# A change to a kernel

A Trainium2 kernel in raw Bass. Each change is traced through the code before it is run; then its result is given, and at the end why.

## The inputs

From the reference program:

~~~python
D_MODEL = 1024
BATCH = 1
SEQ = 512
DEPTH = 1
ATT_HEADS = 8
ATT_HEAD_DIM = 64
ATT_WIDTH = ATT_HEADS * ATT_HEAD_DIM
ROPE_FRACTION_DIV = 4
ATT_ROPE_DIM = ATT_HEAD_DIM // ROPE_FRACTION_DIV
ROPE_THETA = 500000.0
IDX_HEADS = 4
IDX_DIM = 64
IDX_ROPE_DIM = IDX_DIM // ROPE_FRACTION_DIV
TOPK_MAX = 256
Q_BLOCK = 128
RET_HEADS = 4
RET_QK_DIM = 64
RET_V_DIM = 128
RET_QK_WIDTH = RET_HEADS * RET_QK_DIM
RET_V_WIDTH = RET_HEADS * RET_V_DIM
RET_CHUNK = 128
RET_THETA = 10000.0
MIX_WIDTH = ATT_WIDTH + RET_V_WIDTH
SPLITS = (ATT_WIDTH, ATT_WIDTH, ATT_WIDTH, ATT_WIDTH,
          IDX_HEADS * IDX_DIM, IDX_DIM, IDX_HEADS,
          RET_QK_WIDTH, RET_QK_WIDTH, RET_V_WIDTH, RET_V_WIDTH)
IN_WIDTH = 4 * ATT_WIDTH + IDX_HEADS * IDX_DIM + IDX_DIM + IDX_HEADS + 2 * RET_QK_WIDTH + 2 * RET_V_WIDTH
EPS = 1e-6
kernel_name = "hymba_dsa_retention_gated_layer"
_drawn_inputs = setup_inputs
def setup_inputs(seed: int = 0) -> dict:
    key = jax.random.key(seed)
    kx, kg, kin, kout, kf = jax.random.split(key, 5)
    x = jax.random.normal(kx, (BATCH, SEQ, D_MODEL), jnp.float32)
    norm_gain = 1.0 + 0.02 * jax.random.normal(kg, (DEPTH, D_MODEL), jnp.float32)
    w_in = jax.random.normal(kin, (DEPTH, D_MODEL, IN_WIDTH), jnp.float32) * (D_MODEL ** -0.5)
    w_out = jax.random.normal(kout, (DEPTH, MIX_WIDTH, D_MODEL), jnp.float32) * (MIX_WIDTH ** -0.5)
    final_gain = 1.0 + 0.02 * jax.random.normal(kf, (D_MODEL,), jnp.float32)
    return {"x": x, "norm_gain": norm_gain, "w_in": w_in, "w_out": w_out, "final_gain": final_gain}
def setup_inputs(seed=0):
    import zlib
    import numpy as np
    out = dict(_drawn_inputs(seed))
    spreads = {}
    factors = {'norm_gain': 2.987, 'final_gain': 2.874}
    for name, (base, spread) in spreads.items():
        noise = np.random.default_rng([zlib.crc32(name.encode()), seed]).standard_normal(out[name].shape)
        drawn = base * np.exp(spread * noise) if base else spread * noise
        out[name] = __import__('jax').numpy.asarray(drawn.astype(out[name].dtype))
    for name, factor in factors.items():
        out[name] = (out[name] * factor).astype(out[name].dtype)
    return out
~~~

## The kernel

This version passes the check below. Parts that the changes do not touch are left out, as marked.

~~~python
from contextlib import ExitStack
import numpy as np
import concourse.bass as bass
from concourse import mybir
F32 = mybir.dt.float32
F32R = mybir.dt.float32r
ALU = mybir.AluOpType
ACT = mybir.ActivationFunctionType
P = 128
SEQ, D_MODEL = 512, 1024
MT = SEQ // P
KT = D_MODEL // P
HEADS, HD = 8, 64
ATT_W = HEADS * HD
IDX_HEADS, IDX_DIM = 4, 64
ROPE_HALF = HD // 4 // 2
ROPE_THETA = 500000.0
TOPK = min(256, SEQ // 4)
RH, RQK, RV = 4, 64, 128
# ... lines 20 to 24 left out
NEVER = -2e38
IDX_W = IDX_HEADS * IDX_DIM + IDX_DIM + IDX_HEADS
BASE = 4 * ATT_W
CHUNKS = [("idx", BASE, IDX_W), ("q", 0, ATT_W), ("k", ATT_W, ATT_W), ("v", 2 * ATT_W, ATT_W),
          ("ret_qk", BASE + IDX_W, 2 * RH * RQK),
          ("ret_v", BASE + IDX_W + 2 * RH * RQK, RH * RV),
          ("att_gate", 3 * ATT_W, ATT_W),
          ("ret_gate", BASE + IDX_W + 2 * RH * RQK + RH * RV, RH * RV)]
NCH = len(CHUNKS)
CW = 512
OUT_CH = D_MODEL // CW
KH = KT // 2
KQ = 2
QS = KT // KQ
UNITS = QS * (NCH + OUT_CH)
RAW, RING = 3, 6
GROUPS = NCH * MT
OUT_PIECES = [(m, n * CW, CW) for n in range(OUT_CH) for m in range(MT)]
OUT_PIECES[-1:] = [(MT - 1, D_MODEL - CW + w, CW // 2) for w in (0, CW // 2)]
# ... lines 44 to 50 stand in the diff
VISITS = [(b, (2 * i, 2 * i + 1), ATT0 + PAIRS * b + 2 * i + 1) for b in range(2) for i in range(PAIRS // 2)]
VISITS += [(b, (p,), ATT0 + PAIRS * b + p) for b in range(2, MT) for p in range(PAIRS)]
NV = len(VISITS)
VISIT_AT = {slot: v for v, (_, _, slot) in enumerate(VISITS)}
HEADS_TO = [sum(2 * len(pairs) for _, pairs, _ in VISITS[:v]) for v in range(NV + 1)]
JOINED = 6
VALUES_AT = {}
for v, (_, _, slot) in enumerate(VISITS):
    VALUES_AT.setdefault(slot + (3 if v >= JOINED and v % 2 == 0 else 2), []).append(v)
VISITS_TO = [sum(block < b for block, _, _ in VISITS) for b in range(MT + 1)]
RET0 = MT * C_AG
STASHED = 2
TOPK0 = 6
ROUNDS = TOPK // 8
WARM_UP = 9
BY_K = 2
APART = QS + RAW
TAB_WIDTHS = [("att_cos", MT * ROPE_HALF), ("att_sin", MT * 2 * ROPE_HALF),
              ("ret_cos", MT * RET_HALF), ("ret_sin", MT * 2 * RET_HALF), ("decay", RH * P),
# ... lines 70 to 75 left out
IDX_ROW = 6 * IDX_DIM + IDX_HEADS
NORM = KT
FIRST_ROW = SEQ + IDX_W
def tables():
# ... lines 80 to 83 left out
    def rope(half, theta):
# ... lines 85 to 87 left out
        s = np.sin(ang).reshape(MT, P, half).transpose(1, 0, 2)
# ... lines 89 to 104 left out
def key_tables():
# ... lines 106 to 109 left out
    for x, sign in ((0, -2.0), (1, 2.0)):
        t[0, :, x * ROPE_HALF:(x + 1) * ROPE_HALF] = 2.0 * np.cos(ang)
        t[1, :, x * ROPE_HALF:(x + 1) * ROPE_HALF] = sign * np.sin(ang)
    return np.ascontiguousarray(t.reshape(2, P, SEQ).transpose(1, 0, 2).reshape(P, 2 * SEQ))
def first_chunk(x, norm_gain, w_in):
    x = x[0].reshape(SEQ, KT, P).transpose(2, 1, 0)
    w = w_in[0][:, BASE:BASE + IDX_W].reshape(KT, P, IDX_W).transpose(1, 0, 2)
    both = np.concatenate([x, w], axis=2).reshape(P, KT * FIRST_ROW)
    return np.concatenate([norm_gain[0].reshape(KT, P).T, both], axis=1)
def unit_source(u, w_in, w_out):
    c = u // QS
    if c < NCH:
        _, c0, w = CHUNKS[c]
        src = w_in[0]
    else:
        c0, w, src = CW * (c - NCH), CW, w_out[0]
    k0 = KQ * (u % QS)
    return src[k0 * P:(k0 + KQ) * P, c0:c0 + w].rearrange("(k p) c -> p k c", p=P), w
def splits_at(slot):
    u = QS * (slot // MT + 1)
    units = {0: [u], 1: [u + 1], 3: [u + 2, u + 3]}
    return [x for x in units.get(slot % MT, []) if x < UNITS]
# ... lines 132 to 138 stand in the diff
def visit_heads(v):
    b, pairs, _ = VISITS[v]
    return [(2 * p + hh, hh, slice(i * CW // 2, i * CW // 2 + (b + 1) * P)) for hh in range(2) for i, p in enumerate(pairs)]
def heads_through(v, hh):
    return HEADS_TO[v] + (hh + 1) * len(VISITS[v][1])
# ... lines 144 to 150 stand in the diff
    c = g // MT
    if g < 0 or g >= GROUPS or c not in (0, C_RQK):
        return None
    return g if c == 0 else g - 3 * MT
def hymba_layer(nc, x, w_in, w_out, final_gain, table, first, key_table, out):
    with ExitStack() as ctx:
        def sb(name, shape, dt=F32):
            return ctx.enter_context(nc.sbuf_tensor(name, shape, dt))
        def sem(name):
            return ctx.enter_context(nc.semaphore(name))
        tab = sb("tab", [P, TAB_W])
        ident_t = sb("ident_t", [P, P])
        ident = ident_t[:, :]
        xT_hi = sb("xT_hi", [P, KT, SEQ], F32R)
        xT_lo = sb("xT_lo", [P, KT, SEQ], F32R)
        w_raw = sb("w_raw", [P, RAW, KQ * CW])
        w_hi = sb("w_hi", [P, RING, KQ * CW], F32R)
        w_lo = sb("w_lo", [P, RING, KQ * CW], F32R)
        with nc.sbuf_tensor("k_stack", [P, HEADS, SEQ], F32R) as k_stack:
            pass
        x_h = sb("x_h", [P, MT, D_MODEL])
        h_out = x_h
# ... lines 173 to 175 left out
        q_hl = sb("q_hl", [P, HEADS, P], F32R)
        q_lh = sb("q_lh", [P, HEADS, P], F32R)
        with nc.sbuf_tensor("idx_stack", [P, IDX_HEADS + 2, SEQ], F32R) as idx_stack:
            idx_q, idx_kh, idx_kl = idx_stack[:, 0:IDX_HEADS, :], idx_stack[:, IDX_HEADS, :], idx_stack[:, IDX_HEADS + 1, :]
        retT = sb("retT", [P, 6, SEQ])
        qrT, krT, qxT = retT[:, 0:2, :], retT[:, 2:4, :], retT[:, 4:6, :]
        v_att = sb("v_att", [P, MT, ATT_W])
        v_ret = sb("v_ret", [P, MT, RH * RV])
        kz = sb("kz", [P, MT - 1, RH * RQK])
        zt = sb("zt", [P, 2, CW])
        keys = [None] + [sb(f"keys{b}", [P, (b + 1) * P]) for b in range(1, MT)]
        keys_turned = keys[2][0:IDX_DIM, 0:P]
        top8 = sb("top8", [P, 8])
        work = sb("work", [P, 4, SEQ])
        prob_odd = sb("prob_odd", [P, 2, SEQ])
        probs = [work[:, 0:2, :], prob_odd[:, :, :]]
        probT = [work[:, 2 + hh, :].rearrange("p (j t) -> p j t", j=MT) for hh in range(2)]
        probT_odd = [qT[:, :, (2 + hh) * P:(3 + hh) * P] for hh in range(2)]
        def prob_turned(v):
# ... lines 195 to 201 stand in the diff
        first_k = [first_in[k // KH][:, lo:lo + FIRST_ROW]
                   for k in range(KT) for lo in [(NORM if k < KH else 0) + (k % KH) * FIRST_ROW]]
        xT_raw = [t[:, 0:SEQ] for t in first_k]
        x_rows = [v_ret[:, 0:2, :], v_ret[:, 2:4, :], v_att[:, 0:2, :], v_att[:, 2:4, :]]
        x_rows = [t.rearrange("p a c -> p (a c)") for t in x_rows]
        th = sb("th", [P, CW])
        tmp = sb("tmp", [P, CW])
        rope_a, rope_b = th, tmp
        st_sb = sb("st_sb", [P, RH * P])
        q_pad = sb("q_pad", [P, 2, 2, P])
        half_rstd_row = sb("half_rstd_row", [P, SEQ])
        state = zt[:, :, :].rearrange("p n (a e) -> p n a e", a=2)
        small = sb("small", [P, 104])
        squares = [half.rearrange("p a c -> p (a c)") for half in (work[:, 0:2, :], work[:, 2:4, :])]
        ssq, rstd, half_rstd = small[:, 8:12], small[:, 12:16], small[:, 16:20]
        row_max = small[:, 0:4]
        neg_max = small[:, 4:8]
        den = small[:, 24:40].rearrange("p (b h) -> p b h", b=2)
        rden = small[:, 40:48].rearrange("p (s h) -> p s h", s=2)
# ... lines 221 to 223 left out
        x_again = retT[:, 0:4, :]
        fgain = retT[:, 4:6, :].rearrange("p a c -> p (a c)")
# ... lines 226 to 228 left out
        def sems(names):
            return [sem(n) for n in names.split()]
        tab_early_in, tab_in, fgain_in, left_stored, right_stored = sems(
            "tab_early_in tab_in fgain_in left_stored right_stored")
        first_in_k = [sem(f"first_in_k{k}") for k in range(KQ * BY_K)]
        rows_in = [sem(f"rows_in{m}") for m in range(MT)]
        first_unit_in = [None] * BY_K + [sem(f"first_unit_in{u}") for u in range(BY_K, QS)]
        apart_in = sem("apart_in")
        raw_in = [sem(f"raw_in{i}") for i in range(RAW)]
        again_in = [sem(f"again_in{i}") for i in range(4)]
        warm_up_zero, ident_zero, ident_done, warmed, minus_half_done = sems(
            "warm_up_zero ident_zero ident_done warmed minus_half_done")
        xhi_done, xlo_done = sems("xhi_done xlo_done")
        keys_out, keys_back = sems("keys_out keys_back")
        whi_first = [sem(f"whi_first{u}") for u in range(BY_K)]
        wlo_first = [sem(f"wlo_first{u}") for u in range(BY_K)]
        sq_act, sq_dve, rstd_done, hrstd_done = sems("sq_act sq_dve rstd_done hrstd_done")
        whi_done, wlo_done, w_used, proj_done, z_done, z_scaled = sems(
            "whi_done wlo_done w_used proj_done z_done z_scaled")
        rope_step, rope_done, rope_dve_step, rope_dve_done, t_done, t_evac, kz_done, qx_done = sems("rope_step rope_done rope_dve_step rope_dve_done t_done t_evac kz_done qx_done")
        idx_lo_done, idx_mm, relu_done, score_step, round_step, mask_done = sems(
            "idx_lo_done idx_mm relu_done score_step round_step mask_done")
        key_table_in, key_table_done, swapped_in, swapped_zeroed, turned_sined, turned_cosed, turned_roped, khi_done = sems(
            "key_table_in key_table_done swapped_in swapped_zeroed turned_sined turned_cosed turned_roped khi_done")
        klo_done, q_hi_done, q_rest_done, q_lo_done, qk_done, max_done, negmax_done, exp_done = sems(
            "klo_done q_hi_done q_rest_done q_lo_done qk_done max_done negmax_done exp_done")
        rden_done, p_scaled = sems("rden_done p_scaled")
        pt_done, pt_evac, pv_done, y_stashed, att_mixed = sems(
            "pt_done pt_evac pv_done y_stashed att_mixed")
        tanh_done, rgate_done, az_done, agate_done = sems("tanh_done rgate_done az_done agate_done")
        rstd_spread, rstd_turned, rstd_row_done = sems("rstd_spread rstd_turned rstd_row_done")
        q_pad_zeroed, q_padded, idx_z_zeroed = sems("q_pad_zeroed q_padded idx_z_zeroed")
        state_zeroed, st_mm, st_evac, kv_mm, state_step = sems("state_zeroed st_mm st_evac kv_mm state_step")
        ret_mm, ret_sq, ret_step, y_ret_psum, ret_mixed = sems("ret_mm ret_sq ret_step y_ret_psum ret_mixed")
        mixT_mm, att_hi_done, att_lo_done, ret_hi_done, ret_lo_done = sems(
            "mixT_mm att_hi_done att_lo_done ret_hi_done ret_lo_done")
        h_part, h_added, h_gained, h_sq, h_step, left_ready, right_ready, h_sq_last = sems(
            "h_part h_added h_gained h_sq h_step left_ready right_ready h_sq_last")
        def T(name):
            lo, hi = TAB[name]
            return tab[:, lo:hi]
        def z_bank(g):
            return bank[g] if g < MT else proj_ps[g % 2]
        def idx_t_ps(m):
            return bank[(4, 5, 6, 3)[m]]
        def ring_slot(u):
            i = u - QS - (u > APART)
            return i % RAW, i // RAW + 1
        def raw_unit(u):
            w = unit_source(u, w_in, w_out)[1]
            if u < QS:
# ... lines 280 to 288 left out
        def index_rope(pair, a, b):
            ms, heads = slice(2 * pair, 2 * pair + 2), IDX_HEADS + 2
# ... lines 291 to 293 left out
            sin = T("att_sin").rearrange("p (m h d) -> p m h d", m=MT, h=1)[:, ms, :, :].broadcast_to([P, 2, heads, 2 * ROPE_HALF])
            return ta, tb, z, cos, sin
# ... lines 296 to 301 left out
        def _(sp):
            def load_unit(u):
                if u > APART:
                    sp.wait_ge(wlo_done, u - RAW + (u > APART + RAW))
# ... lines 306 to 313 left out
            for u in range(BY_K, QS):
# ... lines 315 to 318 left out
            load_unit(QS)
            load_unit(QS + 1)
            load_unit(QS + 2)
            load_unit(QS + 3)
# ... lines 323 to 332 left out
            for u in range(2 * QS, UNITS - 1):
                load_unit(u)
                if u == APART + RAW:
                    sp.wait_ge(wlo_done, APART + 1)
                    sp.dma_start(prob_odd[:, :, :].rearrange("p a t -> p (a t)"), key_table).then_inc(key_table_in, 16)
# ... lines 338 to 351 left out
        def _(pe):
# ... lines 353 to 355 left out
            def first_products(u, kk):
# ... lines 357 to 365 left out
                pe.wait_ge(xlo_done, k + 1)
# ... lines 367 to 371 left out
                else:
                    pe.wait_ge(wlo_done, u + 1)
# ... lines 374 to 377 left out
            def first_tile_keys(u):
                t, keys_of = slice(0, P), slice(IDX_HEADS * IDX_DIM, (IDX_HEADS + 1) * IDX_DIM)
                for w, xT in ((w_hi, xT_hi), (w_lo, xT_hi), (w_hi, xT_lo)):
                    for kk in range(KQ):
                        mm = pe.matmul(z_bank(0)[0:IDX_DIM, 0:P], split_unit(w, u)[:, kk, keys_of], xT[:, KQ * u + kk, t],
                                       start=u == 0 and kk == 0 and w is w_hi and xT is xT_hi,
                                       stop=u == QS - 1 and kk == KQ - 1 and xT is xT_lo)
                mm.then_inc(w_used if u < QS - 1 else proj_done, 1)
# ... lines 386 to 389 left out
            def last_products(u, m):
                o, t = z_bank(m)[:, 0:IDX_W], slice(m * P, (m + 1) * P)
                for kk in range(KQ):
# ... lines 393 to 395 left out
                    mm = pe.matmul(o, xT_lo[:, k, t], split_unit(w_hi, u)[:, kk, :], start=False, stop=k == KT - 1)
                mm.then_inc(proj_done, 1)
            def proj(g, q):
# ... lines 399 to 403 left out
                u = QS * c + q
# ... lines 405 to 418 left out
                pe.wait_ge(wlo_done, u + 1)
# ... lines 420 to 422 left out
                for kk in range(KQ):
                    k = KQ * q + kk
                    xh, xl = (t[:, k, m * P:(m + 1) * P] for t in (xT_hi, xT_lo))
                    first, last = k == 0, k == KT - 1
                    if c in (C_Q, C_K, C_AG):
# ... lines 428 to 435 left out
                if q == QS - 1:
# ... lines 437 to 459 left out
            def index_logits(b):
                pe.wait_ge(idx_lo_done, b + 1)
                for h in range(IDX_HEADS):
                    n = IDX_HEADS * (b - 1) + h
                    if n >= IDX_HEADS:
                        pe.wait_ge(relu_done, n - IDX_HEADS + 1)
                    else:
                        pe.wait_ge(z_done, MT)
                    if b == 1 and h == IDX_HEADS - 1:
# ... lines 469 to 471 left out
                    pe.matmul(o, q, idx_kl[:, 0:cols(b)], start=False, stop=True).then_inc(idx_mm, 1)
# ... lines 473 to 506 left out
            def scores(v):
# ... lines 508 to 511 left out
                for h, hh, k in visit_heads(v):
                    if v == 0:
                        pe.wait_ge(relu_done, IDX_HEADS * (MT - 1))
# ... lines 515 to 528 left out
            def ret_kv(n):
                pe.wait_ge(st_evac, n + 1)
                pe.wait_ge(kz_done, n + 1)
                for h in range(RH):
                    r = 64 * (h % 2)
                    mm = pe.matmul(mid_ps[r:r + 64, (h // 2) * RV:(h // 2 + 1) * RV],
                                   kz[:, n, h * RQK:(h + 1) * RQK], v_ret[:, n, h * RV:(h + 1) * RV],
                                   start=True, stop=True)
                mm.then_inc(kv_mm, 1)
            def ret_out(n):
                pe.wait_ge(st_evac, n + 1)
                pe.wait_ge(state_step, RH * min(n + 1, MT - 1))
                for p in range(2):
# ... lines 542 to 544 left out
                    for h in (2 * p, 2 * p + 1):
                        mm = pe.matmul(mid_ps[:, h * RV:(h + 1) * RV], st_sb[:, h * P:(h + 1) * P],
                                       v_ret[:, n, h * RV:(h + 1) * RV], start=(n == 0), stop=(n == 0 or h % 2 == 1))
# ... lines 548 to 557 left out
            for u in range(QS - 1):
# ... lines 559 to 563 left out
            first_tile_keys(QS - 2)
            pe.wait_ge(xlo_done, KT)
            pe.wait_ge(wlo_done, QS)
            first_tile_keys(QS - 1)
            for m in range(1, MT):
                last_products(QS - 1, m)
                if m == 2:
                    turn_keys()
            for g in range(MT, GROUPS + OUT_GROUPS):
# ... lines 573 to 583 left out
                if g == MT * C_Q + 2:
# ... lines 585 to 607 left out
        def _(act):
            def split_hi(u):
                if u == APART:
                    act.wait_ge(apart_in, 16)
                elif u >= QS:
                    act.wait_ge(raw_in[ring_slot(u)[0]], 16 * ring_slot(u)[1])
                if u >= RING:
                    c, q = (u - RING) // QS, (u - RING) % QS
                    if q == QS - 1:
                        act.wait_ge(proj_done, MT * (c + 1))
                    else:
                        act.wait_ge(w_used, (QS - 1) * c + q + 1)
# ... lines 620 to 638 left out
            for u in range(BY_K, QS):
# ... lines 640 to 643 left out
            def project_out(g):
# ... lines 645 to 657 left out
                if c == C_K and m % 2 == 0:
# ... lines 659 to 668 left out
                elif c == C_Q:
                    act.activation(qT[:, m, :], src[:, :], ACT.Copy).then_inc(z_done, 1)
                elif c == C_K:
# ... lines 672 to 674 left out
                    act.activation(keys_raw[:, m, :], src[:, :], ACT.Copy).then_inc(z_done, 1)
                elif c in (C_V, C_RV):
                    if c == C_RV and m == 0:
                        act.wait_ge(klo_done, 4)
                    dst = (v_att if c == C_V else v_ret)[:, m, :]
# ... lines 680 to 686 left out
                    else:
                        act.wait_ge(rope_done, 2 * MT)
                    if i < MT:
                        act.wait_ge(az_done, i + 1)
                        act.activation(th[:, :], attT[:, i, :], ACT.Tanh).then_inc(tanh_done, 1)
                    else:
                        act.activation(th[:, :], src[:, :], ACT.Tanh, scale=half_rstd[:, m:m + 1]).then_inc(tanh_done, 1)
            def transposed_out(g):
                i = transposed(g)
                if i is None:
                    return
                c, m = g // MT, g % MT
                t = slice(m * P, (m + 1) * P)
                act.wait_ge(t_done, i + 1)
                if c == 0:
                    ps = idx_t_ps(m)
                    for hh in range(2 if m else 0):
                        act.activation(idx_q[0:64, hh::2, t], ps[64 * hh:64 * hh + 64, 0:2 * P].rearrange(
                            "p (a t) -> p a t", a=2), ACT.Copy)
# ... lines 706 to 727 stand in the diff
                    act.activation(k_stack[0:64, hh + 4 * half:hh + 4 * half + 3:2, :],
                                   keys_raw[64 * hh:64 * hh + 64, 2 * half:2 * half + 2, :], ACT.Copy).then_inc(khi_done, 1)
            def relus(b):
                for h in range(IDX_HEADS):
                    n = IDX_HEADS * (b - 1) + h
                    act.wait_ge(idx_mm, n + 1)
                    if b >= 2:
                        act.wait_ge(score_step, 5 * (b - 2) + h + 1)
                    act.activation(work[:, h, 0:cols(b)], idx_ps[h][:, 0:cols(b)], ACT.Relu).then_inc(relu_done, 1)
            def round_q(b, dst, r, hh):
                return act.activation(dst[r:r + 64, hh::2, :], qT[64 * hh:64 * hh + 64, :, b * P:(b + 1) * P], ACT.Copy)
            def block_q_hi(b):
                if b:
                    act.wait_ge(qk_done, HEADS * b)
                else:
                    act.wait_ge(turned_roped, 1)
                round_q(b, q_hl, 0, 0)
                round_q(b, q_lh, 64, 1).then_inc(q_hi_done, 1)
# ... lines 746 to 798 left out
            def ret_hi(m):
                act.wait_ge(proj_done, GROUPS - MT + m + 1)
                act.wait_ge(mixT_mm, m + 1)
                act.activation(xT_hi[:, KH:KT, m * P:(m + 1) * P], trans_ps[1][:, :].rearrange("p (k t) -> p k t", k=KH),
# ... lines 803 to 806 left out
            split_hi(QS)
            split_hi(QS + 1)
            act.wait_ge(proj_done, 1)
            act.activation(keys_turned, z_bank(0)[0:IDX_DIM, 0:P], ACT.Copy).then_inc(keys_out, 1)
            split_hi(QS + 2)
            project_out(0)
            project_out(1)
            split_hi(QS + 3)
            project_out(2)
            project_out(3)
            square_x(0)
            square_x(2)
            square_x(3)
            for g in range(MT, GROUPS + OUT_GROUPS):
                if 0 <= g - (GROUPS - 2) < MT - 1:
                    att_hi(g - (GROUPS - 2))
                if 0 <= g - (GROUPS - 1) < MT:
                    ret_hi(g - (GROUPS - 1))
                for u in splits_at(g):
                    split_hi(u)
                if g == MT + 1:
                    transposed_out(0)
                    transposed_out(1)
                if g >= MT + 2:
                    transposed_out(g - 2)
                if MT + 2 <= g <= 2 * MT:
                    relus(g - MT - 1)
                if g == MT * C_Q + 2:
# ... lines 835 to 842 stand in the diff
                    transposed_out(2)
                    transposed_out(3)
                next_block = block_split_at(g)
                if next_block is not None:
                    block_q_hi(next_block)
                if g in VISIT_AT:
                    exps(VISIT_AT[g])
                if next_block is not None:
                    block_q_rest(next_block)
                if g - 1 in VISIT_AT:
                    probT_out(VISIT_AT[g - 1])
                if RET0 <= g < RET0 + 2 * MT and (g - RET0) % 2 == 1:
                    ret_squares((g - RET0) // 2)
                for b in range(STASHED):
                    if VISIT_AT.get(g - 2) == VISITS_TO[b + 1] - 1:
                        stash_y(b)
                if g in VISIT_AT:
                    scale_probs(VISIT_AT[g])
                if g - (GROUPS - 2) == MT - 1:
# ... lines 862 to 883 left out
        def _(pool):
            step = 0
            def xi_times_q(m):
                t = slice(m * P, (m + 1) * P)
                pool.wait_ge(t_evac, MT + m + 1)
                pool.tensor_tensor(qxT[:, :, t], qrT[:, :, t], T("xi").rearrange("p (a t) -> p a t", a=2),
                                   ALU.mult).then_inc(qx_done, 1)
# ... lines 891 to 895 left out
            def rsqrt(out, ms, eps_at, done, count, more=None):
                n = ms.shape[1]
                if more is None:
                    pool.tensor_scalar(eps_at, ms, EPS, None, ALU.add).then_inc(done, 1)
                else:
                    pool.tensor_scalar(eps_at, ms, more, EPS, ALU.add, ALU.add).then_inc(done, 1)
                pool.wait_ge(done, count + 1)
                pool.tensor_tensor(out, eps_at, minus_half[:, 0:n], ALU.pow).then_inc(done, 1)
                pool.wait_ge(done, count + 2)
# ... lines 905 to 907 left out
                               pattern=[[-1, P]], channel_multiplier=1).then_inc(ident_done, 1)
            pool.memset(q_pad[:, :, :, :], 0.0).then_inc(q_pad_zeroed, 1)
            pool.memset(idx_z[:, 0, 0:IDX_HEADS * IDX_DIM], 0.0).then_inc(idx_z_zeroed, 1)
            pool.memset(minus_half, -0.5).then_inc(minus_half_done, 1)
            pool.wait_ge(minus_half_done, 1)
            def x_rstd(pair):
                pool.wait_ge(sq_act, 2 * pair + 1)
                pool.wait_ge(sq_dve, 1)
                c = slice(2 * pair, 2 * pair + 2)
                rsqrt(rstd[:, c], ssq[:, c], ms_eps[:, c], rstd_done, 2 * pair)
                pool.tensor_scalar(half_rstd[:, c], rstd[:, c], 0.5, None, ALU.mult).then_inc(hrstd_done, 1)
            ta, tb, z, cos, sin = index_rope(0, rope_a, rope_b)
            pool.wait_ge(tab_early_in, 16)
            pool.wait_ge(z_done, 2)
            for x in range(2):
                here, there = rope_halves(x)
                chain(pool.tensor_tensor(ta[:, :, :, here], z[:, :, :, here], cos, ALU.mult))
                last = chain(pool.tensor_tensor(tb[:, :, :, here], z[:, :, :, there], sin[:, :, :, here], ALU.mult))
            pool.wait_ge(rope_step, last)
# ... lines 927 to 932 stand in the diff
                "p (m t) -> p m t", t=1).broadcast_to([P, MT, P])).then_inc(rstd_spread, 1)
            def scale_tables():
                pool.wait_ge(key_table_in, 16)
                pool.wait_ge(rstd_row_done, 1)
# ... lines 937 to 952 stand in the diff
            for g in range(MT, GROUPS):
                i = transposed(g)
                if i is None:
                    continue
                c, m = g // MT, g % MT
                ret = c == C_RQK
                heads = 8
                half = RET_HALF if ret else ROPE_HALF
                z4 = zt[:, g % 2, 0:heads * HD].rearrange("p (h d) -> p h d", h=heads)
                z = z4[:, :, 0:2 * half].rearrange("p h (s e) -> p h s e", s=2)
                ta = rope_a[:, 0:heads * 2 * half].rearrange("p (h s e) -> p h s e", h=heads, s=2)
                tb = rope_b[:, 0:heads * 2 * half].rearrange("p (h s e) -> p h s e", h=heads, s=2)
                cos = T("ret_cos" if ret else "att_cos")[:, m * half:(m + 1) * half]
                sin = T("ret_sin" if ret else "att_sin")[:, 2 * m * half:2 * (m + 1) * half]
                cos = cos.rearrange("p (h e) -> p h e", h=1).broadcast_to([P, heads, half])
                sin = sin.rearrange("p (h s e) -> p h s e", h=1, s=2)
                if ret:
                    pool.wait_ge(tab_in, 16)
                zg = g + 1
                pool.wait_ge(z_done, zg)
                pool.wait_ge(rope_done, i)
                for s in range(2):
                    if i == 2 * MT - 1 and s:
                        pool.wait_ge(q_lo_done, 2)
                    chain(pool.tensor_tensor(ta[:, :, s, :], z[:, :, s, :], cos, ALU.mult))
                    last = chain(pool.tensor_tensor(tb[:, :, s, :], z[:, :, 1 - s, :],
                                                    sin[:, :, s, :].broadcast_to([P, heads, half]), ALU.mult))
                pool.wait_ge(rope_step, last)
                add = pool.tensor_tensor(z, ta, tb, ALU.add)
                add.then_inc(rope_done, 1)
                if m < MT - 1:
                    pool.wait_ge(rope_done, i + 1)
                    pool.tensor_tensor(kz[:, m, :].rearrange("p (h d) -> p h d", h=RH), z4[:, RH:2 * RH, :],
                                       T("zeta").rearrange("p (h d) -> p h d", d=1).broadcast_to([P, RH, RQK]),
                                       ALU.mult).then_inc(kz_done, 1)
# ... lines 988 to 1005 left out
            for n in range(MT):
# ... lines 1007 to 1012 left out
                pool.tensor_scalar(rcoef, ret_r, half_rstd[:, n:n + 1], None, ALU.mult).then_inc(ret_step, 1)
                pool.wait_ge(ret_step, 3 * n + 3)
            for m in range(MT):
# ... lines 1016 to 1020 left out
                pool.tensor_scalar(out_ms1[:, m:m + 1], left, right, EPS, ALU.add, ALU.add).then_inc(h_part, 1)
# ... lines 1022 to 1025 left out
        def _(dve):
            def split_lo(u):
                dve.wait_ge(whi_done, u + 1)
                dve.tensor_tensor(split_unit(w_lo, u), raw_unit(u), split_unit(w_hi, u).bitcast(F32),
                                  ALU.subtract).then_inc(wlo_done, 1)
            dve.memset(th[:, 0:P], 0.0).then_inc(warm_up_zero, 1)
            def x_lo(k):
                dve.wait_ge(xhi_done, k + 1)
                dve.scalar_tensor_tensor(out=xT_lo[:, k, :], in0=xT_raw[k], scalar=gain[:, k:k + 1],
                                         in1=xT_hi[:, k, :].bitcast(F32), op0=ALU.mult,
                                         op1=ALU.subtract).then_inc(xlo_done, 1)
            def square_x(m):
                dve.wait_ge(rows_in[m], 16)
                dve.tensor_tensor_reduce(out=squares[1], in0=x_rows[m], in1=x_rows[m], scale=1.0 / D_MODEL,
                                         scalar=0.0, op0=ALU.mult, op1=ALU.add, accum_out=ssq[:, m:m + 1]).then_inc(sq_dve, 1)
            def scale_z(m):
                dve.wait_ge(z_done, m + 1)
                dve.wait_ge(hrstd_done, m // 2 + 1)
                z = idx_z[:, m, :] if m else idx_z[:, 0, IDX_HEADS * IDX_DIM:6 * IDX_DIM]
                dve.tensor_scalar(z, z, rstd[:, m:m + 1], None, ALU.mult).then_inc(z_scaled, 1)
            def first_lo(u, kk):
# ... lines 1047 to 1050 left out
                dve.tensor_tensor(split_unit(w_lo, u)[:, kk, :], raw_unit(u)[:, kk, :],
                                  split_unit(w_hi, u)[:, kk, :].bitcast(F32), ALU.subtract).then_inc(wlo_done if kk else wlo_first[u], 1)
# ... lines 1053 to 1057 left out
            for u in range(BY_K, QS):
# ... lines 1059 to 1061 left out
            split_lo(QS)
            split_lo(QS + 1)
            split_lo(QS + 2)
            split_lo(QS + 3)
            square_x(1)
            ta, tb, z, cos, sin = index_rope(1, st_sb[:, 0:CW // 2], st_sb[:, CW // 2:CW])
            dve.wait_ge(tab_early_in, 16)
            dve.wait_ge(z_done, MT)
            for x in range(2):
                here, there = rope_halves(x)
                dve.tensor_tensor(ta[:, :, :, here], z[:, :, :, here], cos, ALU.mult).then_inc(rope_dve_step, 1)
                dve.tensor_tensor(tb[:, :, :, here], z[:, :, :, there], sin[:, :, :, here], ALU.mult).then_inc(rope_dve_step, 1)
            dve.wait_ge(rope_dve_step, 4)
            dve.tensor_tensor(z[:, :, :, 0:2 * ROPE_HALF], ta, tb, ALU.add).then_inc(rope_dve_done, 1)
            dve.wait_ge(rope_done, MT)
            scale_z(0)
            scale_z(1)
            dve.wait_ge(rope_dve_done, 1)
            scale_z(2)
            scale_z(3)
            def index_lo(m):
                t, ps = slice(m * P, (m + 1) * P), idx_t_ps(m)
                dve.wait_ge(t_evac, m + 1)
                for hh in range(2 if m else 0):
                    dve.tensor_tensor(idx_q[64:128, hh::2, t], ps[64 * hh:64 * hh + 64, 0:2 * P].rearrange(
                        "p (a t) -> p a t", a=2), idx_q[0:64, hh::2, t].bitcast(F32), ALU.subtract)
                dve.tensor_tensor(idx_kl[:, t], ps[:, 2 * P:3 * P], idx_kh[:, t].bitcast(F32),
                                  ALU.subtract).then_inc(idx_lo_done, 1)
            def cosine(of_keys):
                z = keys_raw if of_keys else qT
                dve.wait_ge(key_table_done, 1)
                dve.wait_ge(swapped_in, 16 * 4 * (of_keys + 1))
                for n in range(PAIRS):
                    dve.tensor_tensor(z[:, n, :], z[:, n, :], key_cos, ALU.mult).then_inc(turned_cosed, 1)
            def key_lo(hh):
                for half in range(2):
                    heads = slice(hh + 4 * half, hh + 4 * half + 3, 2)
                    dve.wait_ge(khi_done, 2 * hh + half + 1)
                    dve.tensor_tensor(k_stack[64:128, heads, :], keys_raw[64 * hh:64 * hh + 64, 2 * half:2 * half + 2, :],
                                      k_stack[0:64, heads, :].bitcast(F32), ALU.subtract).then_inc(klo_done, 1)
            def block_q_lo(b):
                dve.wait_ge(q_hi_done, b + 1)
                for hh in range(2):
                    for dst, r in ((q_hl, 64), (q_lh, 0)):
                        upper = (q_hl[0:64, 0::2, :], q_lh[64:128, 1::2, :])[hh]
                        ins = dve.tensor_tensor(dst[r:r + 64, hh::2, :], qT[64 * hh:64 * hh + 64, :, b * P:(b + 1) * P],
                                                upper.bitcast(F32), ALU.subtract)
                ins.then_inc(q_lo_done, 1)
            def index_scores(b):
                dve.wait_ge(z_scaled, b + 1)
                for h in range(IDX_HEADS):
                    dve.wait_ge(relu_done, IDX_HEADS * (b - 1) + h + 1)
                    src, w = work[:, h, 0:cols(b)], w_idx[:, b, h:h + 1]
                    if h == 0:
                        ins = dve.tensor_scalar(keys[b][:, :], src, w, None, ALU.mult)
                    else:
                        dve.wait_ge(score_step, 5 * (b - 1) + h)
                        ins = dve.scalar_tensor_tensor(out=keys[b][:, :], in0=src, scalar=w, in1=keys[b][:, :],
                                                       op0=ALU.mult, op1=ALU.add)
# ... lines 1121 to 1124 left out
                dve.tensor_tensor(diag, diag, T("causal"), ALU.add).then_inc(score_step, 1)
            def topk_round(r):
                b = 1 + r // ROUNDS
# ... lines 1128 to 1132 left out
                if r % ROUNDS == ROUNDS - 1:
                    dve.wait_ge(round_step, 2 * r + 2)
                    dve.tensor_scalar(keys[b][:, :], keys[b][:, :], NEVER, MASKED, ALU.is_gt, ALU.mult).then_inc(mask_done, 1)
            def masked_max(v):
# ... lines 1137 to 1143 left out
                for i, (h, hh, k) in enumerate(visit_heads(v)):
                    dve.wait_ge(qk_done, heads_through(v, hh))
                    mask = keys[b][:, :] if b else T("causal")
                    dve.tensor_tensor_reduce(out=probs[v % 2][:, hh, k], in0=score_ps[hh][:, k], in1=mask, scale=1.0, scalar=TAKEN,
                                             op0=ALU.add, op1=ALU.max, accum_out=row_max[:, i:i + 1]).then_inc(max_done, 1)
                n = HEADS_TO[v + 1] - HEADS_TO[v]
                dve.wait_ge(max_done, HEADS_TO[v + 1])
                dve.tensor_scalar(neg_max[:, 0:n], row_max[:, 0:n], -(HD ** -0.5), None, ALU.mult).then_inc(negmax_done, 1)
            tmp_last_read = [None]
            def att_z(n):
# ... lines 1154 to 1156 left out
                dve.tensor_tensor(attT[:, n, :], proj_ps[g % 2][:, :], half_rstd_row[:, :], ALU.mult).then_inc(az_done, 1)
            def att_gate(n):
                dve.wait_ge(tanh_done, n + 1)
                dve.scalar_tensor_tensor(out=attT[:, n, :], in0=th[:, :], scalar=1.0, in1=attT[:, n, :], op0=ALU.add,
                                         op1=ALU.mult).then_inc(agate_done, 1)
            def ret_gate(m):
# ... lines 1163 to 1167 left out
                dve.scalar_tensor_tensor(out=half if straight else tmp[:, :], in0=th[:, :], scalar=1.0,
                                         in1=proj_ps[(MT * C_RG + m) % 2][:, :], op0=ALU.add,
                                         op1=ALU.mult).then_inc(rgate_done, 1)
                if not straight:
                    dve.wait_ge(rgate_done, m + 1)
                    dve.wait_ge(y_ret_psum, m + 1)
                    dve.tensor_tensor(half, half, tmp[:, :], ALU.mult).then_inc(ret_mixed, 1)
# ... lines 1175 to 1182 left out
            def attention_out(b):
# ... lines 1184 to 1192 left out
                dve.tensor_tensor(attT[:, :, t], y, attT[:, :, t], ALU.mult).then_inc(att_mixed, 1)
            def decayed(n):
# ... lines 1195 to 1197 left out
                dve.tensor_tensor(st_sb[:, :], mid_ps[:, :], T("decay"), ALU.mult).then_inc(st_evac, 1)
            def next_state(n):
# ... lines 1200 to 1206 left out
                for h in range(RH):
# ... lines 1208 to 1212 left out
                    else:
                        ins = dve.scalar_tensor_tensor(out=state[r, n % 2, p, w], in0=state[r, (n - 1) % 2, p, w],
                                                       scalar=T("g_chunk")[r, p:p + 1], in1=kv,
                                                       op0=ALU.mult, op1=ALU.add)
                    ins.then_inc(state_step, 1)
            def retention_out(n):
# ... lines 1219 to 1221 left out
                if n < MT - 1:
                    dve.tensor_tensor(half.rearrange("p (h d) -> p h d", h=RH), y, co, ALU.mult).then_inc(y_ret_psum, 1)
                    return
                dve.wait_ge(*tmp_last_read[0])
                dve.tensor_tensor(tmp[:, :].rearrange("p (h d) -> p h d", h=RH), y, co, ALU.mult).then_inc(y_ret_psum, 1)
                dve.wait_ge(y_ret_psum, n + 1)
                dve.wait_ge(rgate_done, n + 1)
                dve.tensor_tensor(half, half, tmp[:, :], ALU.mult).then_inc(ret_mixed, 1)
# ... lines 1230 to 1234 left out
            def ret_lo(m):
                t = slice(m * P, (m + 1) * P)
                dve.wait_ge(ret_hi_done, m + 1)
                dve.tensor_tensor(xT_lo[:, KH:KT, t], trans_ps[1][:, :].rearrange("p (k t) -> p k t", k=KH),
                                  xT_hi[:, KH:KT, t].bitcast(F32), ALU.subtract).then_inc(ret_lo_done, 1)
            def add_residual(i):
# ... lines 1241 to 1245 left out
                dve.tensor_tensor(h, proj_ps[i % 2][:, 0:width], h, ALU.add).then_inc(h_added, 1)
# ... lines 1247 to 1250 left out
                if i == OUT_GROUPS - 1:
                    dve.wait_ge(h_part, 1)
                    dve.tensor_tensor_reduce(out=tmp[:, 0:width], in0=h, in1=h, scale=1.0 / D_MODEL,
                                             scalar=out_ms1[:, m:m + 1], op0=ALU.mult, op1=ALU.add,
                                             accum_out=out_ms[:, i:i + 1]).then_inc(h_sq_last, 1)
                dve.tensor_tensor(h_out[:, m, w], h, fgain[:, w], ALU.mult).then_inc(h_gained, 1)
            def normalise(m, i):
                dve.wait_ge(h_gained, i + 1)
                dve.wait_ge(h_step, 2 * m + 2)
                w = slice(0, LEFT)
                dve.tensor_scalar(h_out[:, m, w], h_out[:, m, w], out_rstd[:, m:m + 1], None, ALU.mult).then_inc(left_ready, 1)
            for g in range(MT, GROUPS + OUT_GROUPS):
                if 0 <= g - (GROUPS - 2) < MT - 1:
                    att_lo(g - (GROUPS - 2))
                if 0 <= g - (GROUPS - 1) < MT:
                    ret_lo(g - (GROUPS - 1))
                for u in splits_at(g):
                    split_lo(u)
# ... lines 1269 to 1278 stand in the diff
                    add_residual(g - GROUPS)
                    m, c0, w = OUT_PIECES[g - GROUPS]
                    if c0 + w == D_MODEL:
                        normalise(m, g - GROUPS)
                if MT + 2 <= g <= 2 * MT:
                    index_scores(g - MT - 1)
                if MT * C_AG <= g < MT * C_RG:
                    att_z(g - MT * C_AG)
                if g in VISIT_AT:
                    masked_max(VISIT_AT[g])
                if MT * C_AG <= g < MT * C_RG:
                    att_gate(g - MT * C_AG)
                if MT * C_RG <= g < GROUPS:
                    ret_gate(g - MT * C_RG)
                if RET0 <= g < RET0 + 2 * MT and (g - RET0) % 2 == 0:
                    decayed((g - RET0) // 2)
                if block_split_at(g) is not None:
                    block_q_lo(block_split_at(g))
# ... lines 1297 to 1326 left out
~~~

## The check

Each version is built for the chip and then run in the instruction-level simulator with its race detector on. The run must end, and the outputs must be finite and agree with the reference within bounds. A version can fail by a data race, a semaphore race, a deadlock, NaN or inf, wrong values, a read of memory that it has not written, or a refusal by the build. The simulator fills memory that was never written with NaN and refuses most reads of bytes that still belong to an earlier tile.

## Change 1, to the kernel above

~~~diff
--- before.py
+++ after.py
@@ -44,7 +44,8 @@
 OUT_GROUPS = len(OUT_PIECES)
 LEFT = 5 * P
 C_Q, C_K, C_V, C_RQK, C_RV, C_AG, C_RG = range(1, 8)
-SWAP_AT = [MT * (C_Q + 1) + 1, MT * (C_K + 1)]
+SWAP_AT = [MT * (C_Q + 1), MT * (C_K + 1)]
+COSINE_AT = [SWAP_AT[0] + 2, SWAP_AT[1] + 1]
 TURNED = HD + 2 * ROPE_HALF
 ATT0 = MT * C_RQK
 PAIRS = HEADS // 2
@@ -132,7 +133,7 @@
 def visits_before_mix(m):
     return sum(slot + 1 < GROUPS - 1 + m for _, _, slot in VISITS)
 def block_split_at(slot):
-    if slot == ATT0 - 3:
+    if slot == ATT0 - 2:
         return 0
     v = VISIT_AT.get(slot)
     return VISITS[v][0] + 1 if v is not None and v + 1 < NV and VISITS[v + 1][0] != VISITS[v][0] else None
@@ -144,7 +145,7 @@
 def rounds_at(slot):
     done = 0
     for g in range(TOPK0, slot + 1):
-        n = min(4 if g <= 8 else 3 if g <= 12 else 2, ROUNDS * (MT - 1) - done)
+        n = min(3 if g <= 12 else 2, ROUNDS * (MT - 1) - done)
         done += n
     return range(done - n, done) if slot >= TOPK0 else range(0)
 def transposed(g):
@@ -195,7 +196,8 @@
             return probT_odd if v >= JOINED and v % 2 else probT
         mix = sb("mix", [P, MT, 2 * ATT_W])
         attT = mix[:, :, 0:ATT_W]
-        keys_raw, swapped = v_ret, retT[0:TURNED, 0:4, :]
+        keys_raw = v_ret
+        swapped = [x_h[0:TURNED, 2 * i:2 * i + 2, :].rearrange("p m (a t) -> p (m a) t", a=2) for i in range(2)]
         key_cos, key_sin = prob_odd[:, 0, :], prob_odd[:, 1, :]
         first_in = [t[:, :, :].rearrange("p m c -> p (m c)") for t in (mix, x_h)]
         gain = first_in[0][:, 0:NORM]
@@ -706,22 +708,19 @@
                     act.activation(idx_kh[:, t], ps[:, 2 * P:3 * P], ACT.Copy).then_inc(t_evac, 1)
                     return
                 if i == MT:
-                    act.wait_ge(turned_roped, 2)
+                    act.wait_ge(idx_mm, IDX_HEADS * (MT - 1))
                 src = mid_ps[:, :].rearrange("p (a t) -> p a t", a=4)
                 act.activation(retT[:, 0:4, t], src, ACT.Copy).then_inc(t_evac, 1)
             def swap_rows(of_keys):
                 act.wait_ge(z_done, MT * (C_K if of_keys else C_Q) + MT)
-                if of_keys:
-                    act.wait_ge(turned_roped, 1)
-                else:
-                    act.wait_ge(swapped_zeroed, 1)
+                act.wait_ge(swapped_zeroed, of_keys + 1)
                 z = keys_raw if of_keys else qT
                 for hh in range(2):
                     for x in range(2):
                         here, there = rope_halves(x)
                         to = slice(HD * hh + here.start, HD * hh + here.stop)
                         of = slice(HD * hh + there.start, HD * hh + there.stop)
-                        act.dma_start(swapped[to, :, :], z[of, :, :]).then_inc(swapped_in, 16)
+                        act.dma_start(swapped[of_keys][to, :, :], z[of, :, :]).then_inc(swapped_in, 16)
             def key_hi(hh):
                 act.wait_ge(turned_roped, 2)
                 for half in range(2):
@@ -835,8 +834,9 @@
                     rstd_row()
                 if g in SWAP_AT:
                     swap_rows(SWAP_AT.index(g))
-                if g - SWAP_AT[1] - 3 in (0, 1):
-                    key_hi(g - SWAP_AT[1] - 3)
+                if g == SWAP_AT[1] + 4:
+                    key_hi(0)
+                    key_hi(1)
                 if g < GROUPS:
                     project_out(g)
                 if g == MT + 1:
@@ -927,6 +927,10 @@
             pool.tensor_tensor(z[:, :, :, 0:2 * ROPE_HALF], ta, tb, ALU.add).then_inc(rope_done, MT)
             x_rstd(0)
             x_rstd(1)
+            pool.wait_ge(xlo_done, KT)
+            pool.wait_ge(wlo_done, QS)
+            for t in swapped:
+                pool.memset(t, 0.0).then_inc(swapped_zeroed, 1)
             pool.wait_ge(warmed, 1)
             pool.wait_ge(hrstd_done, 2)
             pool.tensor_copy(half_rstd_row[:, :].rearrange("p (m t) -> p m t", m=MT), half_rstd.rearrange(
@@ -937,16 +941,14 @@
                 for t in (key_cos, key_sin):
                     pool.tensor_tensor(t, t, half_rstd_row[:, :], ALU.mult).then_inc(key_table_done, 1)
                 pool.wait_ge(key_table_done, 2)
-                pool.wait_ge(idx_mm, IDX_HEADS * (MT - 1))
-                pool.memset(swapped, 0.0).then_inc(swapped_zeroed, 1)
             def rope_turned(of_keys):
                 z = (keys_raw if of_keys else qT)[0:TURNED, :, :]
                 pool.wait_ge(swapped_in, 16 * 4 * (of_keys + 1))
                 sin = key_sin[0:TURNED, :].rearrange("p (a t) -> p a t", a=1).broadcast_to([TURNED, PAIRS, SEQ])
-                pool.tensor_tensor(swapped, swapped, sin, ALU.mult).then_inc(turned_sined, 1)
+                pool.tensor_tensor(swapped[of_keys], swapped[of_keys], sin, ALU.mult).then_inc(turned_sined, 1)
                 pool.wait_ge(turned_cosed, PAIRS * (of_keys + 1))
                 pool.wait_ge(turned_sined, of_keys + 1)
-                pool.tensor_tensor(z, z, swapped, ALU.add).then_inc(turned_roped, 1)
+                pool.tensor_tensor(z, z, swapped[of_keys], ALU.add).then_inc(turned_roped, 1)
             scale_tables()
             rope_turned(0)
             rope_turned(1)
@@ -1269,10 +1271,11 @@
                 if g == MT + 1:
                     for m in range(MT):
                         index_lo(m)
-                if g - 1 in SWAP_AT:
-                    cosine(SWAP_AT.index(g - 1))
-                if g - SWAP_AT[1] - 4 in (0, 1):
-                    key_lo(g - SWAP_AT[1] - 4)
+                if g in COSINE_AT:
+                    cosine(COSINE_AT.index(g))
+                if g == SWAP_AT[1] + 4:
+                    key_lo(0)
+                    key_lo(1)
                 if g >= RET0 + 1 and (g - RET0) % 2 == 1 and (g - RET0) // 2 < MT - 1:
                     next_state((g - RET0) // 2)
                 if g >= GROUPS:
~~~

### Trace

1. The diff, in order:
   - Constants: `SWAP_AT` goes from [9, 12] to [8, 12]. `COSINE_AT` is [10, 13].
   - `block_split_at` returns block 0 at slot 14 instead of 13.
   - `rounds_at` gives 3 rounds for g up to 12, then 2.
   - `swapped` moves from one view of `retT` to two views of `x_h`, rows 0:80.
   - `transposed_out` at i == MT waits on `idx_mm` 12 instead of `turned_roped` 2.
   - `swap_rows` waits on `swapped_zeroed` of_keys + 1. The keys call no longer waits on `turned_roped`. `swapped_in` is still one semaphore.
   - `key_hi` and `key_lo` both run for hh 0 and 1 at g = 16.
   - On Pool, two memsets move ahead of the `rstd_spread` work, behind `xlo_done` and `wlo_done`. The old memset and its `idx_mm` wait go.
   - `rope_turned` indexes `swapped[of_keys]`. The DVE calls `cosine` through `COSINE_AT`.

2. Shapes of the new views. `x_h[0:80, 2i:2i+2, :]` has 2 x 1024 floats, split as (m a) t with a = 2 and t = 512, which gives [80, 4, 512]. The m stride is 1024 and the a stride 512, so the merge is a regular step. The start partition is 0, and the operands match `z[0:80, :, :]` in `rope_turned`. These are plain SBUF operands, legal for Pool and for DMA.

3. Does the early memset destroy live bytes of `x_h`? `first_in[1]` is `x_h`, holding x and weights for k 4..7, 3344 of its 4096 floats. Its x readers are `x_lo` and the high copies that `x_lo` waits for. `xlo_done` >= KT = 8 closes those. The weight readers are the splits of units 2 and 3; `wlo_done` >= 4 comes after the low splits, and the low splits wait for the high ones. The first loads precede these reads. Unit APART = 7 needs 1024 floats, more than the 752 spare ones. The key table load into `prob_odd` waits for `wlo_done` APART + 1, which fits that unit living there. The memset is ordered.

4. The next owner of these bytes: `k_stack` is 16 KiB per partition, released at once, then `x_h` of 16 KiB is allocated, so the two appear to share storage. `key_hi` waits for `turned_roped` 2, which comes after the last read of `swapped[1]`, and `key_lo` waits for `khi_done` 1..4. Both halves are finished with before `k_stack` is written.

5. `retT` without the old wait: `idx_stack` has the same size and the same release pattern. `transposed_out(16)` runs in Activation slot 18 and waits for `idx_mm` 12, the last index logit. That closes the reads of `idx_q`, `idx_kh` and `idx_kl`. `swapped` no longer lives there. Also, `key_hi(0)` in slot 16 has already waited for `turned_roped` 2 on this queue.

6. Top-k counts. ROUNDS = 16, 48 rounds in all. Slots 6..12 give 21, and then 2 per slot: 33 after slot 18, 48 capped at slot 26. Block 1 completes at slot 11 and is needed at 21. Block 2 completes at 18, needed at 24. Block 3 completes at 26, needed at 28. The first round of block 2, r = 16, falls at slot 11, after its scores at slot 7. Every mask is issued in time.

7. Cycles. Pool now waits for early DVE work that needs nothing from the new memsets. `swap_rows(0)` in slot 8 needs `z_done` 8, raised by `project_out(7)` in slot 7. `block_q_hi(0)` in slot 14 needs `turned_roped` 1, fed by `cosine(0)` in DVE slot 10. `key_hi` in slot 16 needs `cosine(1)`, DVE slot 13. DVE `key_lo` in slot 16 needs the Activation `key_hi` of slot 16, which precedes `project_out(16)` and needs nothing later from the DVE. No cycle appears.

8. `swapped_zeroed`: both increments come from Pool memsets in issue order. Wait 1 before the q copies and wait 2 before the k copies name buffers 0 and 1. The four copies write only rope rows, and the rest stays zero.

9. `swapped_in`: each `swap_rows` issues four DMAs, each adding 16. The q waits are `wait_ge(swapped_in, 64)` on Pool in `rope_turned(0)` and on the DVE in `cosine(0)`. The k waits ask for 128. Question: can a k copy add to the count before all four q copies have landed? Previously `swap_rows(1)` began with `wait_ge(turned_roped, 1)`. That is raised by Pool after its own wait for 64 and after `turned_cosed` 4, which comes after the DVE's wait for 64. The k increments therefore came strictly after both waits. This wait is removed.

10. Other orderings that might replace it, on Activation up to slot 12:
   - `z_done` 12 is raised by Activation itself, through `project_out(11)`. Its PE work needs units 8..11, so `wlo_done` 12, reached in DVE slot 7, before `cosine(0)` in slot 10.
   - `swapped_zeroed` 2 comes from Pool's early part, before `scale_tables` and `rope_turned(0)`.
   - `split_hi(14)` and `split_hi(15)` in slot 11 need loads waiting for `wlo_done` 12 and 13.
   - `split_hi(16)` in slot 12 needs load 16, waiting for `wlo_done` 16 - 3 + 1 = 14. Unit 13 is split in DVE slot 9, still before `cosine(0)`. Its ring wait is `w_used` 9, raised by PE.
   - `relus` waits on `score_step` only from slots up to 8.
   - `block_q_hi(0)`, which waits for `turned_roped` 1, is in slot 14, too late.

   Some Activation lines in `project_out` for C_K are left out; no printed line there touches `turned_roped` or `swapped_in`.

11. Does the shared Activation queue order the copies? The Trainium skill's DMA page says completion is not first-in first-out per issuing engine, and that two DMAs in flight sharing a semaphore can satisfy a wait for the earlier one through the later one's increments. With q copy 4 late, three q copies give 48 and one k copy gives 16, so 64 is met. The DVE then rewrites `qT` in `cosine(0)` while q copy 4 still reads it, and Pool may multiply rows not yet delivered. The time between slots 8 and 12 makes this unlikely in practice, but it is not an ordering.

12. Weighing. Buffers, zeroing, masks and deadlocks close. The exposed place is `swapped_in`: eight DMAs on one semaphore, with the wait that separated the two groups removed. The detector should meet it as a wait of 64 that increments of either group can satisfy, when `swap_rows(1)` issues. The data race on `qT` and `swapped[0]` is its consequence and ranks second. Forecast: a semaphore race.

Verdict before the run: it fails with a semaphore race (chance of passing: 15 in 100).

### Result

The version failed with a semaphore race.

~~~text
SemaphoreRace: Activation (I-2083) increments semaphore 162:swapped_in from 64 to 80 and is not ordered after Pool (I-2557)'s wait for it >= 64, which can be met by Activation (I-2053) (incremented it to 16), Activation (I-2054) (incremented it to 32), Activation (I-2055) (incremented it to 48), Activation (I-2056) (incremented it to 64) and also by Activation (I-2054) (incremented it to 32), Activation (I-2055) (incremented it to 48), Activation (I-2056) (incremented it to 64) and this update: on hardware the wait may pass after either.
~~~

## Trying a fix

Step 9 found this. I-2053 to I-2056 are the four q copies; I-2083, the first k copy, takes swapped_in from 64 to 80 and can replace I-2053 in Pool's wait (I-2557) for 64. Each group needs its own semaphore, also for the DVE's wait in cosine.

~~~diff
--- before.py
+++ after.py
@@ -251,6 +251,7 @@
         idx_lo_done, idx_mm, relu_done, score_step, round_step, mask_done = sems(
             "idx_lo_done idx_mm relu_done score_step round_step mask_done")
-        key_table_in, key_table_done, swapped_in, swapped_zeroed, turned_sined, turned_cosed, turned_roped, khi_done = sems(
-            "key_table_in key_table_done swapped_in swapped_zeroed turned_sined turned_cosed turned_roped khi_done")
+        key_table_in, key_table_done, swapped_zeroed, turned_sined, turned_cosed, turned_roped, khi_done = sems(
+            "key_table_in key_table_done swapped_zeroed turned_sined turned_cosed turned_roped khi_done")
+        swapped_in = [sem(f"swapped_in{i}") for i in range(2)]
         klo_done, q_hi_done, q_rest_done, q_lo_done, qk_done, max_done, negmax_done, exp_done = sems(
             "klo_done q_hi_done q_rest_done q_lo_done qk_done max_done negmax_done exp_done")
@@ -721,5 +722,5 @@
                         to = slice(HD * hh + here.start, HD * hh + here.stop)
                         of = slice(HD * hh + there.start, HD * hh + there.stop)
-                        act.dma_start(swapped[of_keys][to, :, :], z[of, :, :]).then_inc(swapped_in, 16)
+                        act.dma_start(swapped[of_keys][to, :, :], z[of, :, :]).then_inc(swapped_in[of_keys], 16)
             def key_hi(hh):
                 act.wait_ge(turned_roped, 2)
@@ -944,5 +945,5 @@
             def rope_turned(of_keys):
                 z = (keys_raw if of_keys else qT)[0:TURNED, :, :]
-                pool.wait_ge(swapped_in, 16 * 4 * (of_keys + 1))
+                pool.wait_ge(swapped_in[of_keys], 16 * 4)
                 sin = key_sin[0:TURNED, :].rearrange("p (a t) -> p a t", a=1).broadcast_to([TURNED, PAIRS, SEQ])
                 pool.tensor_tensor(swapped[of_keys], swapped[of_keys], sin, ALU.mult).then_inc(turned_sined, 1)
@@ -1093,5 +1094,5 @@
                 z = keys_raw if of_keys else qT
                 dve.wait_ge(key_table_done, 1)
-                dve.wait_ge(swapped_in, 16 * 4 * (of_keys + 1))
+                dve.wait_ge(swapped_in[of_keys], 16 * 4)
                 for n in range(PAIRS):
                     dve.tensor_tensor(z[:, n, :], z[:, n, :], key_cos, ALU.mult).then_inc(turned_cosed, 1)
~~~

Each semaphore now receives exactly four increments of 16, so a wait for 64 needs every copy of its group, and the k copies may still start early. One more semaphore is used; the printed names leave the total likely below the 256 on the core, of which some are reserved. The remaining risk is a second fault in the reuse of x_h or retT, or a left-out line that names swapped_in. The printed waits close those reuses, so a pass is likely. Chance of passing: 84 in 100.

The patched version passed the check.

The run confirms that, with one semaphore per group, this check finds no race, deadlock or wrong value; the patched version was not run on a chip. The patch cures the fault: each wait for 64 now needs its own four copies. It gives up only one more semaphore and keeps every part of the change. Both printed waits on `swapped_in` are mended. The try said that each group needs its own semaphore, which is stricter than the rule: one shared semaphore would also be safe if the k copies were issued only after a wait that all four q copies have landed, such as `act.wait_ge(swapped_in, 64)` before them. The forecast guessed at left-out lines that might name `swapped_in`; the run showed no trouble from them.

## Why change 1 failed

The deciding rule, from the Trainium skill's DMA page, is that completion is not in issue order and a later DMA's increments can fill an earlier wait. Before the change, `act.wait_ge(turned_roped, 1)` put the k copies after both waits for the q total. A chip could therefore read undelivered rows of `swapped[0]`, or overwrite `qT` under a copy; not run.

The trace in hindsight. The trace's forecast was right. Steps 9 to 11 decided it: four increments of 16, a wait for 64, the removed `turned_roped` wait, and no other ordering up to slot 12. Step 11 left out the fourth q copy where the message leaves out the first; the arithmetic, 48 plus 16, is the same.

Step 4 rested on a guess about storage ("appear to share storage"), as did the allocation part of step 5, and step 3's placing of unit 7 rested on left-out lines. Step 10 noted left-out lines for `C_K`; the message confirms that none of them supplied the missing order. The patched version keeps the `x_h` views, the early memsets, the slot moves and the top-k counts, so the check found no fault in them. The consequence that step 12 ranked second, the race on `qT` and `swapped[0]`, is gone with the shared count.

To carry over. When a change removes or replaces a wait in front of a second group of DMAs on one semaphore, check that each increment of the second group is still ordered after every wait for the first group's total, or after all the increments that such a wait counts. Sharing the issuing queue gives neither order. If neither holds, restore an order or give each group its own semaphore.
